# A change to a kernel

A Trainium2 kernel in Tile. Each change is traced through the code before it is run; then its result is given, and at the end why.

## The inputs

From the reference program:

~~~python
D_MODEL = 1024
BATCH = 1
SEQ = 512
DEPTH = 2
CHUNK = 64
N_META = 16
PAD_FRONT = 128 - N_META
Q_BLOCK = 128
NORM_EPS = 1e-6
NEG_INF = -1e30
A_HEADS = 8
A_DIM = 64
IDX_HEADS = 8
IDX_DIM = 64
IDX_SCALE = (IDX_DIM ** -0.5) * (IDX_HEADS ** -0.5)
TOPK_MAX = 256
B_HEADS = 4
B_DK = 64
B_DV = 128
GLA_GATE_RANK = 16
GLA_TAU = 16.0
C_HEADS = 4
C_DK = 64
C_DV = 128
ROPE_BASE = 10000.0
D_HEADS = 8
D_DIM = 64
REL_BUCKETS = 32
REL_MAX_DIST = 128
SPLIT_AB = (A_HEADS * A_DIM, A_HEADS * A_DIM, A_HEADS * A_DIM, A_HEADS * A_DIM,
            IDX_HEADS * IDX_DIM, IDX_DIM, IDX_HEADS,
            B_HEADS * B_DK, B_HEADS * B_DK, B_HEADS * B_DV, B_HEADS * B_DV, GLA_GATE_RANK)
SPLIT_CD = (C_HEADS * C_DK, C_HEADS * C_DK, C_HEADS * C_DV, C_HEADS * C_DV,
            D_HEADS * D_DIM, D_HEADS * D_DIM, D_HEADS * D_DIM, D_HEADS * D_DIM)
W_AB = sum(SPLIT_AB)
W_CD = sum(SPLIT_CD)
MIX_AB = A_HEADS * A_DIM + B_HEADS * B_DV
_drawn_inputs = setup_inputs
def setup_inputs(seed: int = 0) -> dict:
    key = jax.random.key(seed)
    ks = jax.random.split(key, 11)
    n_even = (DEPTH + 1) // 2
    n_odd = DEPTH // 2
    f32 = jnp.float32
    nrm = lambda k, shape, fan: jax.random.normal(k, shape, f32) * fan ** -0.5
    return {
        'x': jax.random.normal(ks[0], (BATCH, SEQ, D_MODEL), f32),
        'meta_tokens': jax.random.normal(ks[1], (N_META, D_MODEL), f32),
        'rel_bias': 0.1 * jax.random.normal(ks[2], (REL_BUCKETS, A_HEADS), f32),
        'norm_g': 1.0 + 0.02 * jax.random.normal(ks[3], (DEPTH, D_MODEL), f32),
        'final_g': 1.0 + 0.02 * jax.random.normal(ks[4], (D_MODEL,), f32),
        'w_in_ab': nrm(ks[5], (n_even, D_MODEL, W_AB), D_MODEL),
        'gla_gate_w2': nrm(ks[6], (n_even, GLA_GATE_RANK, B_HEADS * B_DK), GLA_GATE_RANK),
        'gla_gate_b': 0.1 * jax.random.normal(ks[7], (n_even, B_HEADS * B_DK), f32),
        'w_out_ab': nrm(ks[8], (n_even, MIX_AB, D_MODEL), MIX_AB),
        'w_in_cd': nrm(ks[9], (n_odd, D_MODEL, W_CD), D_MODEL),
        'w_out_cd': nrm(ks[10], (n_odd, MIX_CD, D_MODEL), MIX_CD),
    }
def setup_inputs(seed=0):
    import zlib
    import numpy as np
    out = dict(_drawn_inputs(seed))
    spreads = {}
    factors = {'rel_bias': 8.0, 'final_g': 2.876, 'gla_gate_b': 2.713}
    for name, (base, spread) in spreads.items():
        noise = np.random.default_rng([zlib.crc32(name.encode()), seed]).standard_normal(out[name].shape)
        drawn = base * np.exp(spread * noise) if base else spread * noise
        out[name] = __import__('jax').numpy.asarray(drawn.astype(out[name].dtype))
    for name, factor in factors.items():
        out[name] = (out[name] * factor).astype(out[name].dtype)
    return out
~~~

## The kernel

This version passes the check below. Parts that the changes do not touch are left out, as marked.

~~~python
import math
from contextlib import ExitStack
import concourse.bass as bass
import concourse.tile as tile
from concourse import mybir
from concourse.masks import make_identity
from concourse._compat import with_exitstack
F32 = mybir.dt.float32
F32R = mybir.dt.float32r
I32 = mybir.dt.int32
AF = mybir.ActivationFunctionType
ALU = mybir.AluOpType
AX = mybir.AxisListType
P = 128
DM = 1024
KT = DM // P
NMETA = 16
SEQ = 512
T = NMETA + SEQ
NB = SEQ // P
T0 = NMETA + 2 * P
EPS = 1e-6
NEG = -1e30
MARK = -3e38
TOPK = 128
IDX_SCALE = (64 ** -0.5) * (8 ** -0.5)
AQ, AK, AV, AG, IQ, IK, IW, BQ, BK, BV, BG, BA = (
    0, 512, 1024, 1536, 2048, 2560, 2624, 2632, 2888, 3144, 3656, 4168)
CQ, CK, CV, CG, DQ, DK, DV, DG = 0, 256, 512, 1024, 1536, 2048, 2560, 3072
WCOL = P
SROW = 656
G128 = [math.exp(128.0 * math.log(1.0 - 2.0 ** (-5 - h))) for h in range(4)]
def blk(b):
    return slice(NMETA + P * b, NMETA + P * (b + 1))
class Kernel:
    def __init__(self, ctx, tc, ins, out, dbg=None):
        self.ctx, self.tc, self.nc = ctx, tc, tc.nc
        self.ins, self.out, self.dbg = ins, out, dbg
        nc = self.nc
        pool = lambda name, **k: ctx.enter_context(tc.tile_pool(name=name, bufs=1, **k))
        self.cp = pool("const")
        self.wp = pool("weights")
        self.big = pool("big")
        self.wk = pool("work")
        self.sm = pool("small")
        self.pp = pool("psum", space=bass.MemoryType.PSUM)
        self.dp = pool("scratch", space=bass.MemoryType.DRAM)
        self.n = 0
        self.bg = []
    def name(self, s):
        self.n += 1
        return f"{s}_{self.n}"
    def acc(self):
        t = self.pp.tile([P, 1024], F32, tag="acc", bufs=2, name=self.name("acc"))
        return t[:, 512 - T0:512 - T0 + T]
    def s(self):
        return self.pp.tile([P, 512], F32, tag="s", bufs=2, name=self.name("s"))
    def tr(self):
        return self.pp.tile([P, 512], F32, tag="tr", bufs=1, name=self.name("tr"))
    def pv(self):
        return self.pp.tile([P, 512], F32, tag="pv", bufs=1, name=self.name("pv"))
    def st(self, dt=F32):
        return self.wk.tile([P, T], dt, tag="st", bufs=self.ST, name=self.name("st"))
    def wt(self, dt=F32):
        return self.wk.tile([P, T], dt, tag="wt", bufs=self.WT, name=self.name("wt"))
# ... lines 66 to 81 stand in the diff
        nc = self.nc
        h = hi.bitcast(F32)
        if scale is None:
# ... lines 85 to 103 stand in the diff
    def project(self, src, cols, xh, xl, frames=False, fill=False, order=range(KT)):
# ... lines 105 to 111 stand in the diff
            parts = [(a, slice(NMETA, T))]
        else:
# ... lines 114 to 122 stand in the diff
    def pull(self):
        for g in list(self.bg):
            for _ in range(g[1]):
                if next(g[0], None) is None:
                    self.bg.remove(g)
                    break
    def drain(self):
        for g, _ in self.bg:
            for _ in g:
                pass
        self.bg = []
    def transpose(self, out, in_):
        n, p0 = in_.shape[0], in_.start_partition
        p0 = p0() if callable(p0) else p0
        self.nc.tensor.transpose(out, in_, self.ident[p0:p0 + n, p0:p0 + n])
    def consts(self):
        nc, ins = self.nc, self.ins
# ... lines 140 to 142 left out
        self.one = self.cp.tile([P, 1], F32, name="one")
# ... lines 144 to 148 left out
    def late_consts(self):
        nc, ins = self.nc, self.ins
        def load(name, shape, src, dt=F32):
# ... lines 152 to 156 left out
        self.w2 = self.cp.tile([P, 256], F32, name="w2")
        nc.sync.dma_start(self.w2[96:112, :], ins["gla_gate_w2"][0])
        self.gb = load("gb", [P, 2], ins["gla_gate_b"].rearrange("o (t p) -> p (o t)", p=P))
        self.tri = load("tri", [P, P], ins["c_tri"], I32)
        self.strict = load("strict", [P, P], ins["c_strict"])
        self.dmat = load("dmat", [P, 4, P], ins["c_dmat"])
# ... lines 163 to 169 stand in the diff
        self.attm = []
        for i in range(2):
            t = self.cp.tile([NMETA, NMETA], F32, name=f"attm{i}")
# ... lines 173 to 184 stand in the diff
        nc.scalar.activation(out, ms, AF.Ln, bias=self.eps[:out.shape[0], 0:1], scale=1.0 / n)
        nc.scalar.activation(out, out, AF.Exp, scale=-0.5)
    def load_x(self):
        nc, ins = self.nc, self.ins
        self.hh = self.big.tile([P, KT, T], F32R, tag="hh", name=self.name("hh"))
        self.hl = self.big.tile([P, KT, T], F32R, tag="hl", name=self.name("hl"))
        xs = []
        for b in [None, 0, 1, 2, 3]:
# ... lines 193 to 199 stand in the diff
            ss = self.tiny([P, 2])
            junk = self.wt()
            for j in range(2):
                nc.scalar.activation(junk[:n, :512], halves[j][:n], AF.Square, accum_out=ss[:n, j:j + 1])
            ms = self.tiny([P, 1])
# ... lines 205 to 209 left out
        tr = self.s()
# ... lines 211 to 213 left out
        tmp = self.wt()
        tv = tmp[:, :P].rearrange("p (k c) -> p k c", k=KT)
# ... lines 216 to 218 left out
        for k in range(KT):
            tr = self.s()
# ... lines 221 to 225 left out
    def q_stack(self, a, scale):
        e, o = self.st(F32R), self.st(F32R)
        w = a.shape[1]
        off = T - w
        e, o = e[:, off:], o[:, off:]
        self.hi(e[0:64], a[0:64], scale)
        self.hi(o[64:128], a[64:128], scale)
        self.lo(e[64:128], a[0:64], e[0:64], scale)
        self.lo(o[0:64], a[64:128], o[64:128], scale)
        return e, o, off
    def k_stack(self, a):
        e, o, l = self.st(F32R), self.st(F32R), self.st(F32R)
        self.hi(e[0:64], a[0:64])
        self.hi(o[64:128], a[64:128])
        self.hi(e[64:128], a[0:64])
        self.hi(o[0:64], a[64:128])
        self.lo(l[0:64], a[0:64], e[0:64])
        self.lo(l[64:128], a[64:128], o[64:128])
        return e, o, l
    def qk(self, out, q, k, l, odd, qs, ks):
        nc = self.nc
# ... lines 247 to 263 stand in the diff
            self.transpose(tr[:, 64 * b:64 * b + 64], self.ba[64:128, blk(b)])
        self.iw = self.big.tile([P, NB, 8], F32, tag="iw", name="iw")
        nc.vector.tensor_copy(self.iw, tr[:, :256].rearrange("p (b c) -> p b c", b=NB)[:, :, 0:8])
        self.score = [self.lt() for _ in range(NB)]
        for p in range(4):
            a = self.project(w, IQ + P * p, self.hh, self.hl)
# ... lines 270 to 290 stand in the diff
            nk = NMETA + P * (b + 1)
            nc.gpsimd.memset(self.score[b][0:64, nk - 64:nk], NEG)
        for r in range(TOPK // 8):
            for b in range(NB):
                nk = NMETA + P * (b + 1)
                sc = self.score[b][:, :nk]
# ... lines 297 to 300 left out
        for b in range(NB):
            nk = NMETA + P * (b + 1)
            sc = self.score[b]
# ... lines 304 to 306 left out
    def bias_rows(self):
        nc, ins = self.nc, self.ins
        rb = self.cp.tile([32, 8], F32, name="rb")
# ... lines 310 to 324 left out
        self.reps = []
        for h in range(8):
            t = self.dp.tile([P, SROW], F32, name=f"rep{h}")
            row = self.rows[h:h + 1, :]
# ... lines 329 to 335 stand in the diff
        return t
    def values(self, src, col):
# ... lines 338 to 401 stand in the diff
        c = slice(NMETA, T) if frames else slice(0, T)
        self.mh = self.big.tile([P, KT, T], F32R, tag="hh", name=self.name("mh"))
        self.ml = self.big.tile([P, KT, T], F32R, tag="hl", name=self.name("ml"))
        for f in self.order:
            self.hi(self.mh[:, f, c], self.mx[:, f, c])
            self.lo(self.ml[:, f, c], self.mx[:, f, c], self.mh[:, f, c])
    def gate(self, src, col, frames=False):
        a = self.project(src, col, self.hh, self.hl, frames=frames)
        t = self.gt()
# ... lines 411 to 482 stand in the diff
        self.nc.scalar.copy(v, a)
# ... lines 484 to 490 stand in the diff
        vm = self.sm.tile([NMETA, P], F32, tag="vm", bufs=2, name=self.name("vm"))
        self.nc.scalar.copy(vm, t[:NMETA, :P])
        return vt, vm
    def head_norm(self, src, n, center):
# ... lines 495 to 499 left out
        st = self.tiny([P, 4])
        if center:
# ... lines 502 to 504 left out
            src = ov
        sq = self.wt()
        sv = sq[:n, :c * P].rearrange("p (c e) -> p c e", c=c)
        nc.scalar.activation(sv, src, AF.Square)
        ms = self.tiny([P, 4])
        nc.vector.tensor_reduce(ms[:n, :c], sv, axis=AX.X, op=ALU.add)
# ... lines 511 to 520 stand in the diff
            gb = self.gb[:, p:p + 1]
            l = self.wt()
            nc.scalar.activation(l, a, AF.Abs, bias=gb)
            nc.scalar.activation(l, l, AF.Exp, scale=-1.0)
            nc.scalar.activation(l, l, AF.Ln, bias=self.one[:, 0:1])
            bc = self.wt()
            nc.vector.tensor_scalar(bc, a, gb, 0.0, op0=ALU.add, op1=ALU.min)
            chunks = [(0, NMETA)] + [(NMETA + 64 * i, 64) for i in range(8)]
# ... lines 529 to 535 stand in the diff
            eh = self.wt()
            bv = bc[:, NMETA:].rearrange("p (c i) -> p c i", c=8)
            nc.vector.tensor_tensor(eh[:, NMETA:].rearrange("p (c i) -> p c i", c=8),
                                    bv[:, :, 63:64].broadcast_to([P, 8, 64]), bv, op=ALU.subtract)
            nc.vector.tensor_tensor(eh[:, :NMETA], bc[:, 15:16].broadcast_to([P, NMETA]), bc[:, :NMETA],
# ... lines 541 to 552 left out
            qs = [self.st() for _ in range(2)]
# ... lines 554 to 559 left out
                stack(ks[h], a, h, en, 1.0)
                stack(kh[h], a, h, eh, 1.0)
            for h in range(2):
                head = 2 * p + h
# ... lines 564 to 570 stand in the diff
                sv = s.rearrange("p (b c) -> p b c", b=NB)
                for b in range(NB):
                    nc.tensor.matmul(sv[:, b], ks[h][:, blk(b)], qs[h][:, blk(b)], start=True, stop=True)
                nc.vector.copy_predicated(att, self.tri.unsqueeze(1).broadcast_to([P, NB, P]), sv)
                t = self.tr()
# ... lines 576 to 587 left out
                ss = self.st()
# ... lines 589 to 611 left out
    def finish_head(self, f, on, om, gate):
# ... lines 613 to 616 left out
        tmp = self.mx[:, f]
        nc.vector.tensor_tensor(tmp[:, NMETA:], t, gate[:, NMETA:], op=ALU.mult)
        if om is not None:
            t = self.tr()
            self.transpose(t[:, :NMETA], om[:NMETA, :P])
            nc.vector.tensor_tensor(tmp[:, :NMETA], t[:, :NMETA], gate[:, :NMETA], op=ALU.mult)
    def out_ab(self):
        nc, ins = self.nc, self.ins
# ... lines 625 to 632 stand in the diff
            nc.sync.dma_start(xt[:, :512].rearrange("p (b c) -> p b c", b=NB),
                              ins["x"][0, :, P * f:P * (f + 1)].rearrange("(b p) c -> p b c", p=P))
            nc.sync.dma_start(xm, ins["meta_tokens"][:, P * f:P * (f + 1)])
            r = self.wt()
            t = self.tr()
            for b in range(NB):
                self.transpose(t[:, P * b:P * (b + 1)], xt[:, P * b:P * (b + 1)])
            nc.scalar.copy(r[:, NMETA:], t)
            t = self.tr()
            self.transpose(t[:, :NMETA], xm)
# ... lines 643 to 648 stand in the diff
                q = self.wt()
                nc.scalar.activation(q, self.h[f], AF.Square)
                nc.gpsimd.tensor_tensor(sq, sq, q, op=ALU.add)
# ... lines 652 to 658 stand in the diff
        for f in range(KT):
            t = self.wt()
            nc.vector.scalar_tensor_tensor(t, self.h[f], self.g[:, 1, f:f + 1], rs, op0=ALU.mult, op1=ALU.mult)
            self.hi(self.hh[:, f, :], t)
            self.lo(self.hl[:, f, :], t, self.hh[:, f, :])
    def rotary(self, a, scale):
        nc = self.nc
        w = a.shape[1]
        off = T - w
        raw, sw, out = self.wt(), self.wt(), self.st()
        raw, sw, out = raw[:, off:], sw[:, off:], out[:, off:]
        self.hi(raw, a, scale)
        for q in range(4):
            d = q ^ 1
            nc.sync.dma_start(sw[32 * d:32 * d + 32], raw[32 * q:32 * q + 32])
        nc.gpsimd.tensor_tensor(sw, sw, self.sin[:, off:], op=ALU.mult)
# ... lines 675 to 688 stand in the diff
            nc.vector.tensor_tensor(qx[:, :512].rearrange("p (b c) -> p b c", b=NB),
                                    q.rearrange("p (b c) -> p b c", b=NB),
                                    self.xi[:, p:p + 1, :].broadcast_to([P, NB, P]), op=ALU.mult)
            t = self.tr()
# ... lines 693 to 695 left out
            for h in range(2):
                tv = t.rearrange("p (b h c) -> p b h c", b=NB, h=2)[:, :, h, :]
# ... lines 698 to 702 left out
            for h in range(2):
                nc.scalar.activation(kzm[:, 64 * h:64 * h + 64], t[:NMETA, 64 * h:64 * h + 64], AF.Copy,
                                     scale=self.zeta[:NMETA, 1, 2 * p + h:2 * p + h + 1])
            for h in range(2):
# ... lines 707 to 715 left out
                att = self.wt()
# ... lines 717 to 723 left out
                ss = self.st()
# ... lines 725 to 730 left out
                for b in range(NB):
                    c = slice(P * b, P * (b + 1))
                    nc.tensor.matmul(ov[:, b], av[:, b], vt[:, c], start=True, stop=False)
# ... lines 734 to 802 stand in the diff
                nc.vector.tensor_tensor(y, o[b], r[:, :512], op=ALU.add)
                nc.scalar.activation(r[:, :512], y, AF.Square, accum_out=ss[:, b, n:n + 1])
                ys[b, n] = y
        for b in range(NB):
            rs = self.tiny([P, 1])
# ... lines 808 to 816 left out
    def run(self):
        self.consts()
        self.load_x()
        self.late_consts()
        self.indexer()
# ... lines 822 to 833 stand in the diff
    Kernel(ctx, tc, ins, out, dbg).run()
def _constants():
    import numpy as np
    f = np.float32
    i = np.arange(P)
    same = (i[:, None] // 64 == i[None, :] // 64) & (i[:, None] <= i[None, :])
# ... lines 840 to 854 left out
    cos, sin = np.cos(ang).astype(f), np.sin(ang).astype(f)
    c["c_cos"] = np.ascontiguousarray(np.tile(cos, (4, 1)))
# ... lines 857 to 886 left out
~~~

## The check

Each version is built for the chip and then run in the instruction-level simulator with its race detector on. The run must end, and the outputs must be finite and agree with the reference within bounds. A version can fail by a data race, a semaphore race, a deadlock, NaN or inf, wrong values, a read of memory that it has not written, or a refusal by the build. The simulator fills memory that was never written with NaN and refuses most reads of bytes that still belong to an earlier tile. Tile gives a tile its slot at its first write; tiles of one tag take their slots in the order in which the code first writes them, while other ready work may be reordered; a deadlock over slots is found when the kernel is built.

## Change 1, to the kernel above

~~~diff
--- before.py
+++ after.py
@@ -66,16 +66,22 @@
     def pt(self, dt=F32):
         return self.wk.tile([P, 512], dt, tag="pt", bufs=self.PT, name=self.name("pt"))
     def vt(self, dt=F32):
-        return self.wk.tile([P, 512], dt, tag="vt", bufs=self.VT, name=self.name("vt"))
+        return self.wk.tile([P, 768], dt, tag="vt", bufs=8, name=self.name("vt"))
     def lt(self, dt=F32):
         return self.wk.tile([P, T], dt, tag="lt", bufs=8, name=self.name("lt"))
+    def gv(self):
+        return self.wk.tile([P, 512], F32, tag="gv", bufs=2, name=self.name("gv"))
     def gt(self):
         return self.wk.tile([P, T], F32, tag="gt", bufs=self.GT, name=self.name("gt"))
     def tiny(self, shape):
-        return self.sm.tile(shape, F32, tag="tiny", bufs=16, name=self.name("tiny"))
+        return self.sm.tile(shape, F32, tag="tiny", bufs=12, name=self.name("tiny"))
     def mid(self, shape):
         return self.sm.tile(shape, F32, tag="mid", bufs=4, name=self.name("mid"))
-    ST, WT, PT, VT, GT = 10, 9, 8, 9, 2
+    ST, WT, PT, GT = 9, 13, 8, 2
+    RAW, WB = 5, 5
+    UNITS = ((((0, 0), (1, 144)), (((0, 0, 144), (1, 0, 272)),)),
+             (((2, 0),), (((2, 0, 400),),)),
+             (((3, 0),), (((3, 0, 272),), ((3, 272, 528),))))
     def hi(self, out, src, scale=None):
         self.nc.scalar.activation(out, src, AF.Copy, scale=1.0 if scale is None else scale)
     def lo(self, out, src, hi, scale=None, eng=None):
@@ -85,19 +91,22 @@
             (eng or nc.vector).tensor_tensor(out, src, h, op=ALU.subtract)
         else:
             nc.vector.scalar_tensor_tensor(out, src, scale, h, op0=ALU.mult, op1=ALU.subtract)
-    def weights(self, src, cols, fill=False):
-        nc = self.nc
-        raw = self.wp.tile([P, KT, WCOL], F32, tag="raw", bufs=4, name=self.name("raw"))
+    def weights(self, src, cols, fill, half):
+        nc = self.nc
+        raw = self.raw()
+        r = raw.rearrange("p (k c) -> p k c", k=KT // 2)
         if fill:
             nc.gpsimd.memset(raw, 0.0)
+        src = src[512 * half:512 * (half + 1)]
         for at, lo, n in cols:
-            nc.sync.dma_start(raw[:, :, at:at + n], src[:, lo:lo + n].rearrange("(k p) c -> p k c", p=P))
-        return self.split_w(raw)
+            nc.sync.dma_start(r[:, :, at:at + n], src[:, lo:lo + n].rearrange("(k p) c -> p k c", p=P))
+        return [w.rearrange("p (k c) -> p k c", k=KT // 2) for w in self.split_w(raw)]
+    def raw(self):
+        return self.wp.tile([P, 512], F32, tag="raw", bufs=self.RAW, name=self.name("raw"))
     def split_w(self, raw):
         nc = self.nc
-        shape = list(raw.shape)
-        wh = self.wp.tile(shape, F32R, tag="wh", bufs=2, name=self.name("wh"))
-        wl = self.wp.tile(shape, F32R, tag="wl", bufs=2, name=self.name("wl"))
+        wh = self.wp.tile([P, 512], F32R, tag="wh", bufs=self.WB, name=self.name("wh"))
+        wl = self.wp.tile([P, 512], F32R, tag="wl", bufs=self.WB, name=self.name("wl"))
         self.hi(wh, raw)
         self.lo(wl, raw, wh, eng=nc.gpsimd)
         return wh, wl
@@ -105,7 +114,10 @@
         nc = self.nc
         if isinstance(cols, int):
             cols = [(0, cols, WCOL)]
-        wh, wl = self.weights(src, cols, fill)
+        ws = [None, None]
+        for k in order:
+            if ws[k // 4] is None:
+                ws[k // 4] = self.weights(src, cols, fill, k // 4)
         if frames:
             t = self.pp.tile([P, 1024], F32, tag="acc", bufs=2, name=self.name("acc"))
             a = t[:, :SEQ]
@@ -114,9 +126,10 @@
             a = self.acc()
             parts = [(a[:, :T0], slice(0, T0)), (a[:, T0:T], slice(T0, T))]
         for n, k in enumerate(order):
+            wh, wl = ws[k // 4]
             for i, (w, x) in enumerate(((wh, xh), (wh, xl), (wl, xh))):
                 for o, c in parts:
-                    nc.tensor.matmul(o, w[:, k, :], x[:, k, c], start=n == 0 and i == 0,
+                    nc.tensor.matmul(o, w[:, k % 4, :], x[:, k, c], start=n == 0 and i == 0,
                                      stop=n == KT - 1 and i == 2)
         self.pull()
         return a
@@ -163,7 +176,7 @@
         self.zeta = load("zeta", [P, 2, 4], ins["c_zeta"])
         self.xi = load("xi", [P, 2, P], ins["c_xi"])
         self.att = []
-        for i in range(2):
+        for i in range(1):
             t = self.cp.tile([P, 4, P], F32, name=f"att{i}")
             nc.gpsimd.memset(t, 0.0)
             self.att.append(t)
@@ -173,12 +186,9 @@
             nc.gpsimd.memset(t, 0.0)
             self.attm.append(t)
         self.ptm = []
-        for i in range(2):
-            t = self.cp.tile([80, 512], F32R, name=f"ptm{i}")
-            nc.gpsimd.memset(t.bitcast(F32), 0.0)
+        for i in range(1):
+            t = self.cp.tile([96, 512], F32R, name=f"ptm{i}")
             self.ptm.append(t)
-        self.pmm = self.cp.tile([80, 2, NMETA], F32R, name="pmm")
-        nc.gpsimd.memset(self.pmm.bitcast(F32), 0.0)
         self.iat = 0
     def rstd(self, out, ms, n):
         nc = self.nc
@@ -193,7 +203,7 @@
             n = NMETA if b is None else P
             halves = []
             for j in range(2):
-                t = self.vt() if b is None else self.pt()
+                t = self.gv() if b is None else self.pt()
                 src = ins["meta_tokens"] if b is None else ins["x"][0, P * b:P * (b + 1), :]
                 nc.sync.dma_start(t[:n], src[:, 512 * j:512 * (j + 1)])
                 halves.append(t)
@@ -247,17 +257,27 @@
         r = slice(64, 128) if odd else slice(0, 64)
         nc.tensor.matmul(out, q[:, qs], k[:, ks], start=True, stop=False)
         nc.tensor.matmul(out, q[r, qs], l[r, ks], start=False, stop=True)
+    def qk_banks(self, banks, q, k, kl, odd, frames=False):
+        at = 0
+        for prods in banks:
+            s = self.s()
+            n = 0
+            for b, k0, k1 in prods:
+                qs = slice(P * b, P * (b + 1)) if frames else blk(b)
+                self.qk(s[:, n:n + k1 - k0], q, k, kl, odd, qs, slice(k0, k1))
+                n += k1 - k0
+            yield s[:, :n], at, prods
+            at += n
     def indexer(self):
         nc = self.nc
         w = self.ins["w_in_ab"][0]
         a = self.project(w, [(0, IK, 64), (64, IW, 8), (96, BA, 16)], self.hh, self.hl, fill=True)
-        ik = self.big.tile([P, T], F32R, tag="ik", name="ik")
-        ikl = self.big.tile([P, T], F32R, tag="ikl", name="ikl")
+        ik, ikl = self.st(F32R), self.st(F32R)
         self.hi(ik[0:64], a[0:64])
         self.hi(ik[64:128], a[0:64])
         self.lo(ikl[0:64], a[0:64], ik[0:64])
         self.lo(ikl[64:128], a[0:64], ik[0:64])
-        self.ba = self.big.tile([P, T], F32, tag="ba", name="ba")
+        self.ba = self.lt()
         nc.vector.tensor_copy(self.ba[64:128], a[64:128])
         tr = self.tr()
         for b in range(NB):
@@ -270,21 +290,18 @@
             e, o, _ = self.q_stack(a, 1.0)
             for odd, q in ((0, e), (1, o)):
                 h = 2 * p + odd
-                for b in range(NB):
-                    nk = NMETA + P * (b + 1)
+                for blocks, banks in self.UNITS:
                     r = self.wt()
-                    for k0 in range(0, nk, T0 if nk > 512 else 512):
-                        k1 = min(nk, k0 + (T0 if nk > 512 else 512))
-                        s = self.s()
-                        self.qk(s[:, :k1 - k0], q, ik, ikl, odd, blk(b), slice(k0, k1))
-                        nc.scalar.activation(r[:, k0:k1], s[:, :k1 - k0], AF.Relu, scale=IDX_SCALE)
-                    sc = self.score[b]
-                    if h == 0:
-                        nc.vector.tensor_scalar(sc[:, :nk], r[:, :nk], self.iw[:, b, h:h + 1], 0.0,
-                                                op0=ALU.mult, op1=ALU.add)
-                    else:
-                        nc.vector.scalar_tensor_tensor(sc[:, :nk], r[:, :nk], self.iw[:, b, h:h + 1], sc[:, :nk],
-                                                       op0=ALU.mult, op1=ALU.add)
+                    for s, at, _ in self.qk_banks(banks, q, ik, ikl, odd):
+                        nc.scalar.activation(r[:, at:at + s.shape[1]], s, AF.Relu, scale=IDX_SCALE)
+                    for b, c0 in blocks:
+                        nk = NMETA + P * (b + 1)
+                        sc, rb = self.score[b][:, :nk], r[:, c0:c0 + nk]
+                        iw = self.iw[:, b, h:h + 1]
+                        if h == 0:
+                            nc.vector.tensor_scalar(sc, rb, iw, 0.0, op0=ALU.mult, op1=ALU.add)
+                        else:
+                            nc.vector.scalar_tensor_tensor(sc, rb, iw, sc, op0=ALU.mult, op1=ALU.add)
     def topk(self):
         nc = self.nc
         for b in range(NB):
@@ -329,7 +346,7 @@
             nc.sync.dma_start(t, bass.AP(tensor=row.tensor, offset=row.offset, ap=[[0, P], [1, SROW]]))
             self.reps.append(t)
     def strip(self, h):
-        t = self.big.tile([P, T], F32, tag="strip", bufs=2, name=self.name("strip"))
+        t = self.lt()
         row = self.reps[h][0:1, :]
         src = bass.AP(tensor=row.tensor, offset=row.offset + P - 1, ap=[[SROW - 1, P], [1, T]])
         self.nc.sync.dma_start(t, src)
@@ -338,64 +355,74 @@
         nc = self.nc
         vh = [self.vt(F32R) for _ in range(NB)]
         vl = [self.vt(F32R) for _ in range(NB)]
-        vm = self.vt(F32R)
-        nc.gpsimd.memset(vm[:80].bitcast(F32), 0.0)
+        vm = self.wk.tile([96, 512], F32R, tag="vm", bufs=1, name=self.name("vm"))
+        for t in vh + vl:
+            nc.gpsimd.memset(t.rearrange("p (f c) -> p f c", f=4)[:, :, 64:128].bitcast(F32), 0.0)
         for f in range(4):
             a = self.project(src, col + P * f, self.hh, self.hl)
             v = self.wt()
             nc.scalar.copy(v, a)
-            c = slice(P * f, P * (f + 1))
             t = self.tr()
             for b in range(NB):
                 self.transpose(t[:, P * b:P * (b + 1)], v[:, blk(b)])
+            heads = lambda x: x[:, 192 * f:192 * f + 192].rearrange("p (o c) -> p o c", c=64)[:, 0:3:2, :]
             for b in range(NB):
-                self.hi(vh[b][:, c], t[:, P * b:P * (b + 1)])
-                self.lo(vl[b][:, c], t[:, P * b:P * (b + 1)], vh[b][:, c])
+                tb = t[:, P * b:P * (b + 1)].rearrange("p (o c) -> p o c", o=2)
+                self.hi(heads(vh[b]), tb)
+                self.lo(heads(vl[b]), tb, heads(vh[b]))
+            z = self.tiny([P, 2, NMETA])
+            nc.gpsimd.memset(z, 0.0)
+            nc.gpsimd.tensor_copy(z[0:64, 0], v[0:64, :NMETA])
+            nc.gpsimd.tensor_copy(z[64:128, 1], v[64:128, :NMETA])
+            c = slice(P * f, P * (f + 1))
             t = self.tr()
-            self.transpose(t[:NMETA, :P], v[:, :NMETA])
-            self.hi(vm[0:16, c], t[:NMETA, :P])
-            self.hi(vm[32:48, c], t[:NMETA, :P])
-            self.lo(vm[64:80, c], t[:NMETA, :P], vm[0:16, c])
+            self.transpose(t[:32, :P], z.rearrange("p o c -> p (o c)"))
+            self.hi(vm[0:32, c], t[:32, :P])
+            self.hi(vm[32:64, c], t[:32, :P])
+            self.lo(vm[64:96, c], t[:32, :P], vm[0:32, c])
         return vh, vl, vm
-    def weighted(self, w, v, p):
-        nc = self.nc
-        vh, vl, vm = v
-        c = slice(P * p, P * (p + 1))
-        ptm = self.ptm[self.iat % 2]
+    def vcols(self, t, p, odd):
+        return t[:, 192 * p + 64 * odd:192 * p + 64 * odd + P]
+    def weighted_meta(self, pm, v, p):
+        nc = self.nc
+        ptm = self.ptm[0]
         self.iat += 1
         o = self.pv()
         t = self.tr()
         for b in range(NB):
-            self.transpose(t[:NMETA, P * b:P * (b + 1)], w[b][:, :NMETA])
-        self.hi(ptm[0:16], t[:NMETA])
-        self.hi(ptm[64:80], t[:NMETA])
-        self.lo(ptm[32:48], t[:NMETA], ptm[0:16])
-        for g in range(2):
-            parts = []
-            tiles = [(0, 2 * g, 2), (1, 2 * g, 2), (2, 2 * g, 2), (3, 3, 1)] if g else [(0, 0, 2), (1, 1, 1)]
-            for pair in ([tiles[:2], tiles[2:]] if g else [tiles]):
-                t = self.tr()
-                at = 0
-                for j, b0, nb in pair:
-                    for b in range(b0, b0 + nb):
-                        self.transpose(t[:, at:at + P], w[b][:, blk(j)])
-                        parts_at = at
-                        at += P
-                ph, pl = self.pt(F32R), self.pt(F32R)
-                self.hi(ph[:, :at], t[:, :at])
-                self.lo(pl[:, :at], t[:, :at], ph[:, :at])
-                at = 0
-                for j, b0, nb in pair:
-                    parts.append((j, b0, nb, ph[:, at:at + P * nb], pl[:, at:at + P * nb]))
-                    at += P * nb
-            g0 = 2 * P * g
-            nc.tensor.matmul(o[:, g0:g0 + 2 * P], vm[:80, c], ptm[:, g0:g0 + 2 * P], start=True, stop=False)
-            for i, (j, b0, nb, ph, pl) in enumerate(parts):
-                dst = o[:, P * b0:P * (b0 + nb)]
-                nc.tensor.matmul(dst, vh[j][:, c], ph, start=False, stop=False)
-                nc.tensor.matmul(dst, vh[j][:, c], pl, start=False, stop=False)
-                nc.tensor.matmul(dst, vl[j][:, c], ph, start=False, stop=i == len(parts) - 1)
-        return o
+            self.transpose(t[:32, P * b:P * (b + 1)], pm[:, b].rearrange("p o c -> p (o c)"))
+        self.hi(ptm[0:32], t[:32])
+        self.hi(ptm[64:96], t[:32])
+        self.lo(ptm[32:64], t[:32], ptm[0:32])
+        return o, ptm
+    def weighted_group(self, w, g, v, p, odd, o, ptm):
+        nc = self.nc
+        vh, vl, vm = v
+        tiles = [(0, 2, 2), (1, 2, 2), (2, 2, 2), (3, 3, 1)] if g else [(0, 0, 2), (1, 1, 1)]
+        g0 = 2 * P * g
+        parts = []
+        for pair in ([tiles[:2], tiles[2:]] if g else [tiles]):
+            t = self.tr()
+            at = 0
+            for j, b0, nb in pair:
+                for b in range(b0, b0 + nb):
+                    self.transpose(t[:, at:at + P], w[b][:, blk(j)])
+                    at += P
+            ph, pl = self.pt(F32R), self.pt(F32R)
+            self.hi(ph[:, :at], t[:, :at])
+            self.lo(pl[:, :at], t[:, :at], ph[:, :at])
+            at = 0
+            for j, b0, nb in pair:
+                parts.append((j, b0, nb, ph[:, at:at + P * nb], pl[:, at:at + P * nb]))
+                at += P * nb
+        if not odd:
+            nc.tensor.matmul(o[:, g0:g0 + 2 * P], vm[:, P * p:P * (p + 1)], ptm[:, g0:g0 + 2 * P], start=True, stop=False)
+        for i, (j, b0, nb, ph, pl) in enumerate(parts):
+            dst = o[:, P * b0:P * (b0 + nb)]
+            xh, xl = self.vcols(vh[j], p, odd), self.vcols(vl[j], p, odd)
+            nc.tensor.matmul(dst, xh, ph, start=False, stop=False)
+            nc.tensor.matmul(dst, xh, pl, start=False, stop=False)
+            nc.tensor.matmul(dst, xl, ph, start=False, stop=odd == 1 and i == len(parts) - 1)
     def new_mix(self):
         self.mx = self.big.tile([P, KT, T], F32, tag="mx", name=self.name("mx"))
     def split_mix(self, frames=False):
@@ -411,72 +438,81 @@
         self.nc.scalar.activation(t[:, T - a.shape[1]:], a, AF.Silu)
         self.tc.keep_in_program_order(self.nc.scalar.preload_act_table_set("natural_log_exp_and_others"))
         return t
-    def attention_a(self):
+    def values_a(self):
+        self.va = self.values(self.ins["w_in_ab"][0], AV)
+    def attention_a(self, p):
         nc = self.nc
         w = self.ins["w_in_ab"][0]
-        v = self.values(w, AV)
-        for p in range(4):
-            qe, qo, _ = self.q_stack(self.project(w, AQ + P * p, self.hh, self.hl), 0.125)
-            ke, ko, kl = self.k_stack(self.project(w, AK + P * p, self.hh, self.hl))
-            if p == 0:
-                self.drain()
-            gate = self.gate(w, AG + P * p)
-            tmp = self.mx[:, p]
-            lm = self.tiny([NMETA, 2, NMETA])
-            for odd, q, k in ((0, qe, ke), (1, qo, ko)):
-                h = 2 * p + odd
-                strip = self.strip(h)
-                s = self.s()
-                self.qk(s[:, :NMETA], q, k, kl, odd, slice(0, P), slice(0, NMETA))
-                nc.vector.tensor_tensor(lm[:, odd], s[:NMETA, :NMETA], strip[:NMETA, 400:416], op=ALU.add)
-                mx = self.tiny([P, 5])
-                ls = []
-                for b in range(NB):
+        v = self.va
+        qe, qo, _ = self.q_stack(self.project(w, AQ + P * p, self.hh, self.hl), 0.125)
+        ke, ko, kl = self.k_stack(self.project(w, AK + P * p, self.hh, self.hl))
+        gate = self.gate(w, AG + P * p)
+        tmp = self.mx[:, p]
+        lm = self.tiny([NMETA, 2, NMETA])
+        pm = self.pmt()
+        ws = {}
+        for odd, q, k in ((0, qe, ke), (1, qo, ko)):
+            h = 2 * p + odd
+            strip = self.strip(h)
+            for blocks, banks in self.UNITS:
+                bm = self.wt()
+                mx = self.tiny([P, 2])
+                sums = self.tiny([P, 2])
+                for b, c0 in blocks:
                     nk = NMETA + P * (b + 1)
-                    bm = self.wt()
                     x0 = 384 - P * b
-                    nc.gpsimd.tensor_tensor(bm[:, :nk], strip[:, x0:x0 + nk], self.score[b][:, :nk], op=ALU.add)
-                    cuts = [(0, nk)] if nk <= 512 else [(0, T0), (T0, nk)]
-                    for i, (k0, k1) in enumerate(cuts):
-                        s = self.s()
-                        self.qk(s[:, :k1 - k0], q, k, kl, odd, blk(b), slice(k0, k1))
-                        nc.vector.tensor_tensor_reduce(bm[:, k0:k1], s[:, :k1 - k0], bm[:, k0:k1], 1.0, MARK,
-                                                       ALU.add, ALU.max, mx[:, b + i:b + i + 1])
-                    ls.append(bm)
-                nc.vector.tensor_tensor(mx[:, 3:4], mx[:, 3:4], mx[:, 4:5], op=ALU.max)
-                nc.vector.tensor_scalar(mx[:, 0:4], mx[:, 0:4], -1.0, None, op0=ALU.mult)
-                sums = self.tiny([P, 4])
-                for b in range(NB):
+                    nc.gpsimd.tensor_tensor(bm[:, c0:c0 + nk], strip[:, x0:x0 + nk], self.score[b][:, :nk], op=ALU.add)
+                n = 0
+                for s, at, prods in self.qk_banks(banks, q, k, kl, odd):
+                    s0 = 0
+                    for b, k0, k1 in prods:
+                        c = slice(at + s0, at + s0 + k1 - k0)
+                        nc.vector.tensor_tensor_reduce(bm[:, c], s[:, s0:s0 + k1 - k0], bm[:, c], 1.0, MARK,
+                                                       ALU.add, ALU.max, mx[:, n:n + 1])
+                        s0 += k1 - k0
+                        n += 1
+                nb = len(blocks)
+                if n > nb:
+                    nc.vector.tensor_tensor(mx[:, 0:1], mx[:, 0:1], mx[:, 1:2], op=ALU.max)
+                nc.vector.tensor_scalar(mx[:, :nb], mx[:, :nb], -1.0, None, op0=ALU.mult)
+                for i, (b, c0) in enumerate(blocks):
+                    c = slice(c0, c0 + NMETA + P * (b + 1))
+                    nc.scalar.activation(bm[:, c], bm[:, c], AF.Exp, bias=mx[:, i:i + 1], accum_out=sums[:, i:i + 1])
+                nc.vector.reciprocal(sums[:, :nb], sums[:, :nb])
+                for i, (b, c0) in enumerate(blocks):
                     nk = NMETA + P * (b + 1)
-                    nc.scalar.activation(ls[b][:, :nk], ls[b][:, :nk], AF.Exp, bias=mx[:, b:b + 1],
-                                         accum_out=sums[:, b:b + 1])
-                nc.vector.reciprocal(sums, sums)
-                for b in range(NB):
-                    nk = NMETA + P * (b + 1)
-                    nc.gpsimd.tensor_scalar(ls[b][:, :nk], ls[b][:, :nk], sums[:, b:b + 1], None, op0=ALU.mult)
-                o = self.weighted(ls, v, p)
-                r = slice(64 * odd, 64 * odd + 64)
-                nc.vector.tensor_tensor(tmp[r, NMETA:], o[r], gate[r, NMETA:], op=ALU.mult)
-            m2 = self.tiny([NMETA, 2])
-            nc.vector.tensor_reduce(m2, lm, axis=AX.X, op=ALU.max)
-            nc.vector.tensor_tensor(lm, lm, m2.unsqueeze(2).broadcast_to([NMETA, 2, NMETA]), op=ALU.subtract)
-            nc.scalar.activation(lm, lm, AF.Exp)
-            nc.vector.tensor_reduce(m2, lm, axis=AX.X, op=ALU.add)
-            nc.vector.reciprocal(m2, m2)
-            nc.vector.tensor_tensor(lm, lm, m2.unsqueeze(2).broadcast_to([NMETA, 2, NMETA]), op=ALU.mult)
-            t = self.tr()
+                    nc.gpsimd.tensor_scalar(pm[:, b, odd], bm[:, c0:c0 + NMETA], sums[:, i:i + 1], None, op0=ALU.mult)
+                    c = slice(c0 + NMETA, c0 + nk)
+                    nc.gpsimd.tensor_scalar(bm[:, c], bm[:, c], sums[:, i:i + 1], None, op0=ALU.mult)
+                    ws[odd, b] = bm[:, c0:c0 + nk]
+            s = self.s()
+            self.qk(s[:, :NMETA], q, k, kl, odd, slice(0, P), slice(0, NMETA))
+            nc.vector.tensor_tensor(lm[:, odd], s[:NMETA, :NMETA], strip[:NMETA, 400:416], op=ALU.add)
+        self.pair(ws, pm, v, p, gate, tmp)
+        m2 = self.tiny([NMETA, 2])
+        nc.vector.tensor_reduce(m2, lm, axis=AX.X, op=ALU.max)
+        nc.vector.tensor_tensor(lm, lm, m2.unsqueeze(2).broadcast_to([NMETA, 2, NMETA]), op=ALU.subtract)
+        nc.scalar.activation(lm, lm, AF.Exp)
+        nc.vector.tensor_reduce(m2, lm, axis=AX.X, op=ALU.add)
+        nc.vector.reciprocal(m2, m2)
+        nc.vector.tensor_tensor(lm, lm, m2.unsqueeze(2).broadcast_to([NMETA, 2, NMETA]), op=ALU.mult)
+        t = self.tr()
+        self.transpose(t[:32, :NMETA], lm.rearrange("p o c -> p (o c)"))
+        pmm = self.sm.tile([96, NMETA], F32R, tag="pmm", bufs=1, name=self.name("pmm"))
+        self.hi(pmm[0:32], t[:32, :NMETA])
+        self.hi(pmm[64:96], t[:32, :NMETA])
+        self.lo(pmm[32:64], t[:32, :NMETA], pmm[0:32])
+        t = self.tr()
+        nc.tensor.matmul(t[:, :NMETA], v[2][:, P * p:P * (p + 1)], pmm, start=True, stop=True)
+        nc.vector.tensor_tensor(tmp[:, :NMETA], t[:, :NMETA], gate[:, :NMETA], op=ALU.mult)
+    def pmt(self):
+        return self.sm.tile([P, NB, 2, NMETA], F32, tag="pm", bufs=2, name=self.name("pm"))
+    def pair(self, ws, pm, v, p, gate, tmp):
+        o, ptm = self.weighted_meta(pm, v, p)
+        for g in range(2):
             for odd in range(2):
-                self.transpose(t[:NMETA, 16 * odd:16 * odd + 16], lm[:, odd])
-            tv = t[:NMETA, :32].rearrange("p (o c) -> p o c", o=2)
-            self.hi(self.pmm[0:16], tv)
-            self.hi(self.pmm[64:80], tv)
-            self.lo(self.pmm[32:48], tv, self.pmm[0:16])
-            t = self.tr()
-            nc.tensor.matmul(t[:, :32], v[2][:80, P * p:P * (p + 1)], self.pmm.rearrange("p o c -> p (o c)"),
-                             start=True, stop=True)
-            for odd in range(2):
-                r = slice(64 * odd, 64 * odd + 64)
-                nc.vector.tensor_tensor(tmp[r, :NMETA], t[r, 16 * odd:16 * odd + 16], gate[r, :NMETA], op=ALU.mult)
+                self.weighted_group({b: ws[odd, b] for b in (2 * g, 2 * g + 1)}, g, v, p, odd, o, ptm)
+        self.nc.vector.tensor_tensor(tmp[:, NMETA:], o, gate[:, NMETA:], op=ALU.mult)
     def head_values(self, src, col):
         a = self.project(src, col, self.hh, self.hl)
         v = self.wt()
@@ -484,7 +520,7 @@
         t = self.tr()
         for b in range(NB):
             self.transpose(t[:, P * b:P * (b + 1)], v[:, blk(b)])
-        vt = self.vt()
+        vt = self.gv()
         self.nc.scalar.copy(vt, t)
         t = self.tr()
         self.transpose(t[:NMETA, :P], v[:, :NMETA])
@@ -511,10 +547,10 @@
         self.rstd(ms[:n, :c], ms[:n, :c], P)
         nc.vector.tensor_tensor(ov, src, bc(ms), op=ALU.mult)
         return out
-    def gla(self):
+    def gla(self, p):
         nc = self.nc
         w = self.ins["w_in_ab"][0]
-        for p in range(2):
+        if True:
             a = self.acc()
             for c in (slice(0, T0), slice(T0, T)):
                 nc.tensor.matmul(a[:, c], self.w2[96:112, P * p:P * (p + 1)], self.ba[96:112, c], start=True, stop=True)
@@ -529,7 +565,7 @@
             for c0, cn in chunks:
                 c = slice(c0, c0 + cn)
                 nc.vector.tensor_tensor_scan(bc[:, c], bc[:, c], l[:, c], 0.0, ALU.add, ALU.subtract)
-            ep = self.big.tile([P, T], F32, tag="ep", name=self.name("ep"))
+            ep = self.lt()
             nc.scalar.activation(ep, bc, AF.Exp, scale=1.0 / 16)
             en = self.wt()
             nc.scalar.activation(en, bc, AF.Exp, scale=-1.0 / 16)
@@ -564,7 +600,7 @@
                 r = slice(64 * h, 64 * h + 64)
                 vt, vm = self.head_values(w, BV + P * head)
                 gate = self.gate(w, BG + P * head)
-                att = self.att[self.iat % 2]
+                att = self.att[0]
                 attm = self.attm[self.iat % 2]
                 self.iat += 1
                 s = self.s()
@@ -625,8 +661,9 @@
         w = ins["w_out_ab"][0]
         self.order = [4, 5, 6, 7, 0, 1, 2, 3]
         self.split_mix()
+        self.hd_dram = [self.dp.tile([P, SEQ], F32, name=f"h{f}") for f in range(KT)]
         self.h = [self.lt() for _ in range(KT)]
-        sq = self.big.tile([P, T], F32, tag="ik", name="sq")
+        sq = self.st()
         for f in range(KT):
             xt = self.wt()
             xm = self.mid([NMETA, P])
@@ -643,6 +680,7 @@
             nc.scalar.copy(r[:, :NMETA], t[:, :NMETA])
             a = self.project(w, P * f, self.mh, self.ml, order=self.order)
             nc.vector.tensor_tensor(self.h[f], a, r, op=ALU.add)
+            nc.sync.dma_start(self.hd_dram[f], self.h[f][:, NMETA:])
             if f == 0:
                 nc.scalar.activation(sq, self.h[f], AF.Square)
             else:
@@ -652,7 +690,7 @@
         a = self.acc()
         for c in (slice(0, T0), slice(T0, T)):
             nc.tensor.matmul(a[:, c], self.ones, sq[:, c], start=True, stop=True)
-        rs = self.big.tile([P, T], F32, tag="ikl", name="rs")
+        rs = self.st()
         self.rstd(rs, a, DM)
         self.hh = self.big.tile([P, KT, T], F32R, tag="hh", name=self.name("hh"))
         self.hl = self.big.tile([P, KT, T], F32R, tag="hl", name=self.name("hl"))
@@ -675,14 +713,15 @@
         nc.vector.tensor_tensor(out, raw, self.cos[:, off:], op=ALU.mult)
         nc.vector.tensor_tensor(out, out, sw, op=ALU.add)
         return out
-    def retention(self):
+    def tables(self):
+        nc, ins = self.nc, self.ins
+        self.cos, self.sin = self.lt(), self.lt()
+        nc.sync.dma_start(self.cos, ins["c_cos"])
+        nc.sync.dma_start(self.sin, ins["c_sin"])
+    def retention(self, p):
         nc, ins = self.nc, self.ins
         w = ins["w_in_cd"][0]
-        self.cos = self.big.tile([P, T], F32, tag="ba", name="cos")
-        self.sin = self.big.tile([P, T], F32, tag="ep", name="sin")
-        nc.sync.dma_start(self.cos, ins["c_cos"])
-        nc.sync.dma_start(self.sin, ins["c_sin"])
-        for p in range(2):
+        if True:
             q = self.rotary(self.project(w, CQ + P * p, self.hh, self.hl, frames=True), 1.0)
             k = self.rotary(self.project(w, CK + P * p, self.hh, self.hl), 0.125)
             qx = self.st()
@@ -734,69 +773,74 @@
                     nc.tensor.matmul(ov[:, b], qx[r, c], ss[r, c], start=False, stop=True)
                 on = self.head_norm(ov, P, True)
                 self.finish_head(head, on, None, gate)
-    def stick(self):
+    def values_d(self):
+        self.vd = self.values(self.ins["w_in_cd"][0], DV)
+    def stick(self, p):
         nc = self.nc
         w = self.ins["w_in_cd"][0]
-        v = self.values(w, DV)
-        for p in range(4):
-            qe, qo, off = self.q_stack(self.project(w, DQ + P * p, self.hh, self.hl, frames=True), 0.125)
-            ke, ko, kl = self.k_stack(self.project(w, DK + P * p, self.hh, self.hl))
-            gate = self.gate(w, DG + P * p, frames=True)
-            tmp = self.mx[:, 4 + p]
-            for odd, q, k in ((0, qe, ke), (1, qo, ko)):
-                ws = []
-                for b in range(NB):
-                    nk = NMETA + P * (b + 1)
-                    cuts = [(0, nk)] if nk <= 512 else [(0, T0), (T0, nk)]
-                    l, m = self.wt(), self.wt()
-                    ss = []
-                    for k0, k1 in cuts:
-                        s = self.s()[:, :k1 - k0]
-                        ss.append((s, slice(k0, k1)))
-                        self.qk(s, q, k, kl, odd, slice(P * b, P * (b + 1)), slice(k0, k1))
-                        if k1 == nk:
-                            nc.vector.tensor_tensor(s[:, k1 - k0 - P:], s[:, k1 - k0 - P:], self.strict, op=ALU.add)
-                        nc.scalar.activation(l[:, k0:k1], s, AF.Abs)
-                        nc.vector.tensor_scalar(m[:, k0:k1], s, 0.0, None, op0=ALU.max)
-                    lv, mv = l[:, :nk], m[:, :nk]
-                    nc.scalar.activation(lv, lv, AF.Exp, scale=-1.0)
-                    nc.scalar.activation(lv, lv, AF.Ln, bias=self.one[:, 0:1])
+        qe, qo, _ = self.q_stack(self.project(w, DQ + P * p, self.hh, self.hl, frames=True), 0.125)
+        ke, ko, kl = self.k_stack(self.project(w, DK + P * p, self.hh, self.hl))
+        gate = self.gate(w, DG + P * p, frames=True)
+        pm = self.pmt()
+        ws = {}
+        for odd, q, k in ((0, qe, ke), (1, qo, ko)):
+            for blocks, banks in self.UNITS:
+                l, m = self.wt(), self.wt()
+                ss = []
+                for s, at, prods in self.qk_banks(banks, q, k, kl, odd, frames=True):
+                    n = s.shape[1]
+                    c = slice(at, at + n)
+                    s0 = 0
+                    for b, k0, k1 in prods:
+                        s0 += k1 - k0
+                        if k1 == NMETA + P * (b + 1):
+                            nc.vector.tensor_tensor(s[:, s0 - P:s0], s[:, s0 - P:s0], self.strict, op=ALU.add)
+                    nc.scalar.activation(l[:, c], s, AF.Abs)
+                    nc.vector.tensor_scalar(m[:, c], s, 0.0, None, op0=ALU.max)
+                    ss.append((s, c))
+                w = ss[-1][1].stop
+                nc.scalar.activation(l[:, :w], l[:, :w], AF.Exp, scale=-1.0)
+                nc.scalar.activation(l[:, :w], l[:, :w], AF.Ln, bias=self.one[:, 0:1])
+                for b, c0 in blocks:
+                    c = slice(c0, c0 + NMETA + P * (b + 1))
+                    mv, lv = m[:, c], l[:, c]
                     nc.vector.tensor_tensor_scan(mv[:, ::-1], mv[:, ::-1], lv[:, ::-1], 0.0, ALU.add, ALU.add)
-                    for s, c in ss:
-                        nc.vector.tensor_tensor(m[:, c], s, m[:, c], op=ALU.subtract)
-                    nc.scalar.activation(mv, mv, AF.Exp)
-                    ws.append(m)
-                o = self.weighted(ws, v, p)
-                r = slice(64 * odd, 64 * odd + 64)
-                nc.vector.tensor_tensor(tmp[r, NMETA:], o[r], gate[r, NMETA:], op=ALU.mult)
+                    ws[odd, b] = mv
+                for s, c in ss:
+                    nc.vector.tensor_tensor(m[:, c], s, m[:, c], op=ALU.subtract)
+                nc.scalar.activation(m[:, :w], m[:, :w], AF.Exp)
+                for b, c0 in blocks:
+                    nc.gpsimd.tensor_copy(pm[:, b, odd], m[:, c0:c0 + NMETA])
+        self.pair(ws, pm, self.vd, p, gate, self.mx[:, 4 + p])
     def out_cd(self):
         nc, ins = self.nc, self.ins
         w = ins["w_out_cd"][0]
         self.order = list(range(8))
         self.split_mix(True)
-        gf = [self.vt() for _ in range(2)]
+        gf = [self.gv() for _ in range(2)]
         for n in range(2):
             nc.sync.dma_start(gf[n], ins["final_g"][512 * n:512 * (n + 1)].unsqueeze(0).partition_broadcast(P)
                               if False else bass.AP(tensor=ins["final_g"].tensor, offset=512 * n, ap=[[0, P], [1, 512]]))
         ss = self.cp.tile([P, NB, 2], F32, name="ss")
+        hs = [self.lt() for _ in range(KT)]
+        for f in range(KT):
+            nc.sync.dma_start(hs[f][:, :SEQ], self.hd_dram[f])
         ys = {}
         for n in range(2):
             accs = [self.pp.tile([P, 1024], F32, tag="acc", bufs=2, name=self.name("acc")) for _ in range(2)]
             o = [accs[b // 2][:, 512 * (b % 2):512 * (b % 2 + 1)] for b in range(NB)]
-            for c in range(4):
-                raw = self.wp.tile([P, 2, 512], F32, tag="raw", bufs=4, name=self.name("raw"))
-                nc.sync.dma_start(raw, w[256 * c:256 * (c + 1), 512 * n:512 * (n + 1)].rearrange("(k p) c -> p k c", p=P))
+            for k in range(KT):
+                raw = self.raw()
+                nc.sync.dma_start(raw, w[P * k:P * (k + 1), 512 * n:512 * (n + 1)])
                 wh, wl = self.split_w(raw)
                 for b in range(NB):
-                    for kk in range(2):
-                        k = 2 * c + kk
-                        for i, (m, x) in enumerate(((self.mh, wh), (self.mh, wl), (self.ml, wh))):
-                            nc.tensor.matmul(o[b], m[:, k, blk(b)], x[:, kk, :], start=k == 0 and i == 0,
-                                             stop=k == KT - 1 and i == 2)
+                    for i, (m, x) in enumerate(((self.mh, wh), (self.mh, wl), (self.ml, wh))):
+                        nc.tensor.matmul(o[b], m[:, k, blk(b)], x, start=k == 0 and i == 0,
+                                         stop=k == KT - 1 and i == 2)
             for b in range(NB):
                 t = self.tr()
                 for j in range(4):
-                    self.transpose(t[:, P * j:P * (j + 1)], self.h[4 * n + j][:, blk(b)])
+                    self.transpose(t[:, P * j:P * (j + 1)], hs[4 * n + j][:, P * b:P * (b + 1)])
                 r = self.wt()
                 nc.scalar.copy(r[:, :512], t)
                 y = self.pt()
@@ -822,12 +866,22 @@
         self.bias_rows()
         self.new_mix()
         self.bg.append((self.topk(), 6))
-        self.gla()
-        self.attention_a()
+        self.gla(0)
+        self.values_a()
+        self.gla(1)
+        self.drain()
+        for p in range(4):
+            self.attention_a(p)
         self.out_ab()
         self.new_mix()
-        self.retention()
-        self.stick()
+        self.tables()
+        self.values_d()
+        self.stick(0)
+        self.retention(0)
+        self.stick(1)
+        self.stick(2)
+        self.retention(1)
+        self.stick(3)
         self.out_cd()
 @with_exitstack
 def hybrid_trunk_kernel(ctx: ExitStack, tc: tile.TileContext, ins, out, dbg=None):
~~~

### Trace

1. Hunks in order.
 - Allocators: `vt` becomes [P,768] with bufs=8. `gv` is new, [P,512] with bufs=2. `tiny` goes to 12, ST to 9, WT to 13. RAW, WB and UNITS appear.
 - `weights`/`project`: weights come in two halves of four k tiles, each [P,512].
 - Constants: one `att`, one `ptm` of [96,512], and no constant `pmm`.
 - `load_x`: `gv` for the meta rows.
 - `qk_banks` is new. In the indexer, `ik`/`ikl` use `st`, `ba` uses `lt`, and the loop runs over UNITS.
 - `strip` and `ep` use `lt`.
 - `values`, `weighted_meta`, `weighted_group`, `pair`: both heads land in one pv bank through zero-padded V.
 - `attention_a`, `gla`, `retention`, `stick`: one p per call.
 - `out_ab`: h is stored to DRAM, and `sq`/`rs` use `st`. `out_cd` reloads h.
 - `run`: new order.

2. Weights. `src[512 * half:512 * (half + 1)]` with "(k p) c" gives k=4, which matches r as [P,4,128]. For order [4,5,6,7,0,1,2,3], k=4 loads half 1 and k=0 loads half 0. The matmul uses `ws[k // 4]` and `w[:, k % 4, :]`; k=7 takes half 1, tile 3. The start flag sits on n=0 and the stop flag on n=7. With fill, the memset covers all of raw before the DMAs write cols 0:64, 64:72 and 96:112. Two raw, wh and wl tiles are needed against five slots each. This part is sound.

3. UNITS. nk is 144, 272, 400, 528. Unit 0 puts block 0 at 0 and block 1 at 144, width 416. Unit 1 is 400 wide. Unit 2 is 272 plus 256, so at=272 on the second bank. Every bank is at most 512 and every r at most 528. Can the second product's start=True in one bank spoil the first? The PSUM page of the Trainium skill says first_mm clears bits, not data, over the whole bank. Product 0 has already issued both of its matmuls, and matmuls complete in order, so its data stays.

4. V layout. Pair p holds [head0 | zeros | head1] in 192 columns. The memset writes 64:128 of each 192, and `[:, 0:3:2, :]` writes o=0 and o=2, so all 768 columns are written. `vcols` for p=3, odd=1 is 640:768, that is zeros then head 1; odd=0 is 576:704, head 0 then zeros. Partitions 0-63 of o get head 0 and 64-127 get head 1, adding exact zeros from the other.

5. Meta rows. z is zeroed whole, then z[0:64,0] and z[64:128,1] are filled. The transpose gives rows 16*o+c. vm is hi, hi, lo at 0, 32, 64 and ptm is hi, lo, hi. The products are hi·hi, hi·lo, lo·hi, as wanted. pm[:, b] flattened has the same 16*o+c rows. All 96 rows of vm, ptm and pmm are written before use, so the removed memsets are not missed. Each `lo` has one PSUM and one SBUF input, and the 32-partition writes start at 0, 32 or 64.

6. The pv bank. Could g=1's start clear bits that g=0 still needs? `pair` runs g outer and odd inner. Group g=0 issues meta start, odd 0, then odd 1 with stop on (1,1,1). Only then does g=1, odd 0 start cols 256:512. If odd were the outer loop, the bits would be lost; here the old group is complete. For g=1 the transposes fill 4*128=512 and 3*128=384 columns, and four pt tiles stand against eight. The w dict holds b=2,3, which are the only ones named.

7. Attention arithmetic. Unit 0: n=0 and 1 fill mx, nb=2, no max is taken. Unit 2: n=2 > nb=1, so columns 0 and 1 are merged. Unit 1 uses one column. sums is written at column i before the reciprocal of :nb. The strip slice for b=3 is 0:528 and for b=0 is 384:528. pm is taken from bm before bm's other columns are scaled, and the ranges do not meet. lm is written for both heads before its reduction, and the flattened [16,32] transposes to 32 rows that match vm.

8. Stick. In unit 0 `strict` goes on 16:144 and 288:416; in unit 2 only the second bank's k1 is 528, so 128:256 of that s. `w = ss[-1][1].stop` is 416, 400 or 528 and rebinds w after its last use by `project`/`gate`. The scan restarts per block. Both s tiles of unit 2 stay live until the subtraction, with exactly two slots; nothing asks for a third first.

9. Slots. lt: ba and four scores, two eps and a strip make eight at worst, with earlier ones freeing. The eight h tiles of `out_ab` wait only for strips and scores of finished attention. cos and sin wait for h[0] and h[1], whose last reads are the norm loop and the DRAM store. The eight hs tiles of `out_cd` wait for cos/sin, last read in `retention(1)`. None of these waits needs a later write. wt: six bm plus temporaries against 13. vt: exactly eight, and `values_d` follows the last `attention_a`. gv: two in `load_x`, one per head, two in `out_cd`. tiny: lm plus two per unit, freeing as units end. The gla st count is partly in left-out lines; two qs, the ks and kh pairs and ss suggest about seven of nine.

10. DRAM. `self.hd_dram[f]` is stored from `self.h[f][:, NMETA:]`, 512 wide, after the add. `hs[f][:, :SEQ]` reads it back, and `P*b` replaces blk(b), the matching shift by 16. The DMA page requires a completion wait between such DMAs; both go through one pool tile, whose dependency is tracked. The names h0..h7 are distinct.

11. Space. Changes per partition: raw -6144, wh/wl +4096, vt +6144, gv +4096, vm +2048, WT +8448, ST -2112, tiny -512, pm +1024, pmm +64-128, att -2048, ptm -2048, big tags -12672. Net: +256 bytes. For the total: big 50816, lt 16896, wt 27456, st 19008, pt 16384, vt 24576, gv 4096, vm 2048, gt 4224, weights 30720, small about 5700, constants about 10600, near 212540. The SBUF page leaves about 208 KiB. It fits by a few hundred bytes if left-out constants are small; the old total near 212290 had to fit too. This stays the open risk.

12. Order in `run`. `drain` finishes top-k before any `attention_a` reads score. ba is read by gla(1) and stays held until then. One `att` is shared, but copy_predicated touches only the tri positions, so the zeros elsewhere survive.

13. Weighing: no printed line yields a fault. The riskiest new access is the shared pv accumulation of both heads, closed by the g-outer loop in `pair` and `if not odd:` on the start. What remains is the narrow space total. The forecast is a pass.

Verdict before the run: it passes the check (chance of passing: 80 in 100).

### Result

The version passed the check.

## Why change 1 passed

A near version deadlocked:

~~~text
DeadlockException: Deadlock detected!
Tile lt_1391_7666 (needed by I-7674, InstDMACopy from kernel.py::826) is waiting for a slot of tag 'lt' of pool 'work' (bufs=8); all of that tag's slots are held by lt_1385_7660, lt_1386_7661, lt_1387_7662, lt_1388_7663, lt_1389_7664, lt_1390_7665, lt_900_4982, lt_901_4983.
Tile s_990_5529 (needed by I-5530, InstMatmult from kernel.py::262) is waiting for a slot of tag 's' of pool 'psum' (bufs=2); all of that tag's slots are held by s_988_5518, s_989_5524.
Tile acc_1092_6070 (needed by I-6071, InstMatmult from kernel.py::136) is waiting for a slot of tag 'acc' of pool 'psum' (bufs=2); all of that tag's slots are held by acc_1050_5838, acc_1080_5996.
[cut]
~~~

From that version to this one (the hunks that bear on the fault; 4 others are left out):

~~~diff
--- before.py
+++ after.py
@@ -81,10 +78,9 @@
     def mid(self, shape):
         return self.sm.tile(shape, F32, tag="mid", bufs=4, name=self.name("mid"))
-    ST, WT, PT, GT = 9, 5, 8, 2
+    ST, WT, PT, GT = 9, 13, 8, 2
     RAW, WB = 5, 5
-    GW, HD = (416, 928), (3, 3)
-    GB = (((0, 0), (1, 144)), ((2, 0), (3, 400)))
-    GS = (((0, 416, ((0, 0, 144), (1, 0, 272))),),
-          ((0, 400, ((2, 0, 400),)), (400, 672, ((3, 0, 272),)), (672, 928, ((3, 272, 528),))))
+    UNITS = ((((0, 0), (1, 144)), (((0, 0, 144), (1, 0, 272)),)),
+             (((2, 0),), (((2, 0, 400),),)),
+             (((3, 0),), (((3, 0, 272),), ((3, 272, 528),))))
     def hi(self, out, src, scale=None):
         self.nc.scalar.activation(out, src, AF.Copy, scale=1.0 if scale is None else scale)
@@ -262,4 +258,15 @@
         nc.tensor.matmul(out, q[:, qs], k[:, ks], start=True, stop=False)
         nc.tensor.matmul(out, q[r, qs], l[r, ks], start=False, stop=True)
+    def qk_banks(self, banks, q, k, kl, odd, frames=False):
+        at = 0
+        for prods in banks:
+            s = self.s()
+            n = 0
+            for b, k0, k1 in prods:
+                qs = slice(P * b, P * (b + 1)) if frames else blk(b)
+                self.qk(s[:, n:n + k1 - k0], q, k, kl, odd, qs, slice(k0, k1))
+                n += k1 - k0
+            yield s[:, :n], at, prods
+            at += n
     def indexer(self):
         nc = self.nc
@@ -785,21 +785,22 @@
         ws = {}
         for odd, q, k in ((0, qe, ke), (1, qo, ko)):
-            for g in range(2):
-                l, m = self.hd(g), self.hd(g)
+            for blocks, banks in self.UNITS:
+                l, m = self.wt(), self.wt()
                 ss = []
-                for c0, c1, prods in self.GS[g]:
-                    s = self.s()
-                    at = 0
+                for s, at, prods in self.qk_banks(banks, q, k, kl, odd, frames=True):
+                    n = s.shape[1]
+                    c = slice(at, at + n)
+                    s0 = 0
                     for b, k0, k1 in prods:
-                        self.qk(s[:, at:at + k1 - k0], q, k, kl, odd, slice(P * b, P * (b + 1)), slice(k0, k1))
-                        at += k1 - k0
+                        s0 += k1 - k0
                         if k1 == NMETA + P * (b + 1):
-                            nc.vector.tensor_tensor(s[:, at - P:at], s[:, at - P:at], self.strict, op=ALU.add)
-                    nc.scalar.activation(l[:, c0:c1], s[:, :at], AF.Abs)
-                    nc.vector.tensor_scalar(m[:, c0:c1], s[:, :at], 0.0, None, op0=ALU.max)
-                    ss.append((s[:, :at], slice(c0, c1)))
-                nc.scalar.activation(l, l, AF.Exp, scale=-1.0)
-                nc.scalar.activation(l, l, AF.Ln, bias=self.one[:, 0:1])
-                for b, c0 in self.GB[g]:
+                            nc.vector.tensor_tensor(s[:, s0 - P:s0], s[:, s0 - P:s0], self.strict, op=ALU.add)
+                    nc.scalar.activation(l[:, c], s, AF.Abs)
+                    nc.vector.tensor_scalar(m[:, c], s, 0.0, None, op0=ALU.max)
+                    ss.append((s, c))
+                w = ss[-1][1].stop
+                nc.scalar.activation(l[:, :w], l[:, :w], AF.Exp, scale=-1.0)
+                nc.scalar.activation(l[:, :w], l[:, :w], AF.Ln, bias=self.one[:, 0:1])
+                for b, c0 in blocks:
                     c = slice(c0, c0 + NMETA + P * (b + 1))
                     mv, lv = m[:, c], l[:, c]
@@ -808,6 +809,6 @@
                 for s, c in ss:
                     nc.vector.tensor_tensor(m[:, c], s, m[:, c], op=ALU.subtract)
-                nc.scalar.activation(m, m, AF.Exp)
-                for b, c0 in self.GB[g]:
+                nc.scalar.activation(m[:, :w], m[:, :w], AF.Exp)
+                for b, c0 in blocks:
                     nc.gpsimd.tensor_copy(pm[:, b, odd], m[:, c0:c0 + NMETA])
         self.pair(ws, pm, self.vd, p, gate, self.mx[:, 4 + p])
~~~

The tightest point is `stick`. Each score bank `s` is read by `Abs` and `max`, kept in `ss`, and read again by the final subtract after the scan. A unit may therefore hold no more banks than tag `s` has slots, which is two.

Here `UNITS` gives one, one and two banks. Unit 2 uses widths 272 and 256, and its subtracts release both before the next unit asks for one.

In the near version, `GS[1]` has three banks of widths 400, 272 and 256. The first two wait in `ss`. Their subtracts need the scan, which needs `Exp` and `Ln` over the whole of `l`, and so needs the third bank. That bank needs a slot the first two hold. The message shows this: `s_990_5529`, needed by a matmul, waits while `s_988_5518` and `s_989_5524` hold both slots. That these are the banks of one `GS[1]` pass is likely, since the message names no loop trip.

The `lt` and `acc` waits are likely consequences. Six later `lt` tiles and two older ones, likely `cos` and `sin`, fill tag `lt` because the work that would free the older pair sits behind the stall.

The rule comes from the code (`bufs=2` and the late subtract) and the message. Tile found the deadlock while building, so nothing reached a chip.

The trace in hindsight. The forecast was right. Step 8 decided it: "Both s tiles of unit 2 stay live until the subtraction, with exactly two slots; nothing asks for a third first." The near run confirms what a third would do.

Step 9 is false in "The eight hs tiles of `out_cd` wait for cos/sin". There are eight `lt` slots and cos and sin hold two, so only the last two `hs` tiles wait for them; the message likely shows six already placed. Its conclusion stands.

Step 9's gla `st` count rested on left-out lines. Step 11's total leaned on an estimate of constants partly left out. The pass settles that the space and the slots suffice, not the exact totals.

To carry over. When a change regroups work so that several PSUM tiles stay live until a later read, count the tiles held per group against the tag's `bufs`, and check whether that read depends on a tile not yet placed.
